# A change to a kernel

A Trainium2 kernel in raw Bass. Each change is traced through the code before it is run; then its result is given, and at the end why.

## The inputs

From the reference program:

~~~python
D_MODEL = 1024
BATCH = 1
SEQ = 512
DEPTH = 2
DEC_BATCH = 8
DEC_SEQ = 1
PAST_LEN = 512
PAGE_SIZE = 128
N_EVEN = (DEPTH + 1) // 2
N_ODD = DEPTH // 2
POOL_WIDTH = D_MODEL // 2
POOL_WINDOWS = (2, 4, 8, 16)
POOL_GROUP = POOL_WIDTH // len(POOL_WINDOWS)
POOL_BUF = max(POOL_WINDOWS) - 1
DIFF_HEADS = 4
DIFF_HALF = 64
DIFF_HEAD_DIM = 2 * DIFF_HALF
DIFF_WIDTH = DIFF_HEADS * DIFF_HEAD_DIM
Q_BLOCK = 128
EVEN_IN = POOL_WIDTH + 3 * DIFF_WIDTH
EVEN_MIX = POOL_WIDTH + DIFF_WIDTH
REL_BUCKETS = 32
REL_MAX_DIST = 128
GDN_HEADS = 8
GDN_DK = 128
GDN_DV = 128
GDN_CONV = 4
GDN_CHUNK = 64
GDN_QKV = GDN_HEADS * (2 * GDN_DK + GDN_DV)
ODD_IN = GDN_QKV + GDN_HEADS * GDN_DV + 2 * GDN_HEADS
D_FF = -(-8 * D_MODEL // (3 * 256)) * 256
EPS = 1e-6
kernel_name = 'hybrid_pool_diffattn_gdn_decode_step'
~~~

The reference program's inputs, by name, type and shape:

~~~text
x_prompt: float32 [1, 512, 1024]
x_sample: float32 [8, 1, 1024]
cache_k: float32 [40, 1, 128, 4, 128]
cache_v: float32 [40, 1, 128, 4, 128]
page_table: int32 [8, 4]
state_pool: float32 [1, 8, 15, 512]
state_conv: float32 [1, 8, 3, 3072]
state_delta: float32 [1, 8, 8, 128, 128]
norm_mix: float32 [2, 1024]
norm_ffn: float32 [2, 1024]
norm_final: float32 [1024]
rel_bias: float32 [32, 4]
w_in_even: float32 [1, 1024, 2048]
pool_w: float32 [1, 4, 128, 128]
pool_scale: float32 [1, 512]
lambda_q1: float32 [1, 64]
lambda_k1: float32 [1, 64]
lambda_q2: float32 [1, 64]
lambda_k2: float32 [1, 64]
subln_w: float32 [1, 128]
w_out_even: float32 [1, 1024, 1024]
w_in_odd: float32 [1, 1024, 4112]
conv_w: float32 [1, 4, 3072]
a_log: float32 [1, 8]
dt_bias: float32 [1, 8]
o_norm: float32 [1, 128]
w_out_odd: float32 [1, 1024, 1024]
w_gate_up: float32 [2, 1024, 5632]
w_down: float32 [2, 2816, 1024]
~~~

## The kernel

This version passes the check below. Parts that the changes do not touch are left out, as marked.

~~~python
import concourse.bass as bass
from concourse import mybir
from contextlib import ExitStack
D, SEQ, NDEC, PAST, PAGE = 1024, 512, 8, 512, 128
T = SEQ + NDEC
CH = T // 2
KD = D // 128
H0, HALF = 4, 64
PW = (2, 4, 8, 16)
DFF = 2816
KF = DFF // 128
HG = 8
ORDER0 = (2, 4, 6, 3, 5, 7, 1, 0)
TILE0 = [2 * u + n for u in ORDER0 for n in range(2)]
GROUPS = TILE0[12:]
TILE_AT = {0: 6, 1: 7, 2: 8, 4: 9, 5: 10, 6: 11, 8: 12, 9: 13, 10: 14, 12: 15}
SPLIT_AT = {0: 4, 2: 5, 5: 6, 8: 7, 10: 8}
# ... lines 18 to 24 stand in the diff
LAM0 = 0.2
NEG = -1e30
NB = 640
# ... lines 28 to 31 left out
PHASES = (("in0", 8, 2, KD * 256), ("out0", 4, 2, KD * 256), ("gu0", 22, 2, KD * 256), ("dn0", 8, 1, UNIT),
          ("in1", 16, 2, KD * 256), ("out1", 4, 2, KD * 256), ("gu1", 22, 2, KD * 256), ("dn1", 8, 1, UNIT))
FIRST_UNIT, FIRST_TILE, WORDS = {}, {}, []
_u = _t = 0
for _n, _c, _j, _w in PHASES:
    FIRST_UNIT[_n], FIRST_TILE[_n] = _u, _t
# ... lines 38 to 51 stand in the diff
                 pool_w, pool_state, conv_state, delta_state, rel_tab, onehot, lam_vec, sel64, invcnt, masks,
                 o_y, o_k, o_v, o_pp, o_ps, o_ct, o_cs, o_dp, o_ds):
    f32, f16, i32 = mybir.dt.float32, mybir.dt.float16, mybir.dt.int32
    ALU, ACT, AX = mybir.AluOpType, mybir.ActivationFunctionType, mybir.AxisListType
    MUL, ADD, SUB, MAX, MIN = ALU.mult, ALU.add, ALU.subtract, ALU.max, ALU.min
    ctx = ExitStack()
    with ctx:
# ... lines 59 to 72 left out
        ident = sb("ident", [128, 128])
        ones = sb("ones", [128, 128])
# ... lines 75 to 80 left out
        P = ctx.enter_context(nc.psum_tensor("P", [128, 8, 512], f32))
        pm = [P[:, 2 * j:2 * j + 2, 0:CH] for j in range(2)]
        stat = P[:, 4:6, 0:CH]
        def carver():
            at = [0]
# ... lines 86 to 112 left out
        NKV = 3
# ... lines 114 to 157 left out
        msk = a2(6 * 128).rearrange("p (m n) -> p m n", m=6)
        rows = a2(T)
        tokm = a2(4 * 40).rearrange("p (c n) -> p c n", c=4)
        selb = a2(2 * 128).rearrange("p (m n) -> p m n", m=2)
# ... lines 162 to 167 left out
        d4, kd4 = a2(4), a2(4)
        dS = a2(2 * 1024).rearrange("p (s n) -> p s n", s=2)
        um = a2(512)
        krow, urow = a2(128), a2(128)
        kpad, upadd = a2(64), a2(64)
        od, t8, qkp = a2(8), a2(8), a2(8)
        qkpad, kqr = a2(256), a2(256)
        ud = upadd.rearrange("p (t x) -> p t x", t=2)[:, :, 0:4]
        kd2 = kpad.rearrange("p (t x) -> p t x", t=2)[:, :, 0:4]
        pick = a2(4)
# ... lines 178 to 184 stand in the diff
        wabf = rest[:, 4 * T:4 * T + 320]
        wabh, wabl = (rest[:, 4 * T + 320 + 160 * i:4 * T + 480 + 160 * i].bitcast(f16).rearrange(
            "p (k n) -> p k n", k=KD) for i in range(2))
# ... lines 188 to 230 left out
        conv_done, tail_done, convd_done, csilu = (sem("conv_done"), sem("tail_done"), sem("convd_done"),
                                                   sem("csilu"))
# ... lines 233 to 235 left out
        S = {n: head_done[e] for e, tiles in HEAD_TILES.items() for n in tiles}
        def G(name, n):
            e = next(e for e, tiles in HEAD_TILES.items() if name in tiles)
            at = [i for i, t in enumerate(HEAD_TILES[e]) if t == name]
            h, i = divmod(n - 1, len(at))
            return head_done[e], len(HEAD_TILES[e]) * h + at[i] + 1
        st_in = [sem(f"st_in{i}") for i in range(2)]
        st_out = [sem(f"st_out{i}") for i in range(2)]
        dprep, kqt_ps, kqs_ps, du, du_ps, krow_s, urow_s, um_s, outer_ps, sdec, snew, zsilu = (
            sem("dprep"), sem("kqt_ps"), sem("kqs_ps"), sem("du"), sem("du_ps"), sem("krow_s"),
            sem("urow_s"), sem("um_s"), sem("outer_ps"), sem("sdec"), sem("snew"), sem("zsilu"))
        o1sq, o1stat, o1ln, o1rs, yo, yz, m1_hi, m1_lo = (sem("o1sq"), sem("o1stat"), sem("o1ln"), sem("o1rs"),
                                                          sem("yo"), sem("yz"), sem("m1_hi"), sem("m1_lo"))
        block = ctx.enter_context(nc.Block())
        def bh(i):
# ... lines 251 to 260 stand in the diff
        def _(sp):
            def weights(src, u, j, index, words):
                if not isinstance(u, int) or u >= 2:
                    sp.wait_ge(hi_ready, u - 1)
                    sp.wait_ge(lo_ready, u - 1)
                sp.dma_start(stage[:, j, 0:words], src[index].rearrange("a p n -> (a p) n")
                             if not isinstance(index, int) else src[index]).then_inc(w_in[j], 16)
            def stream(src, name, skip=0, until=None):
                base = FIRST_UNIT[name]
                n, words = [(c, w) for a, c, _, w in PHASES if a == name][0]
                with sp.Fori(skip // 2, (until or n) // 2) as i:
                    for j in range(2):
                        weights(src, base + 2 * i + j, j, bass.ds(2 * i + j, 1), words)
            def load_kv(n):
                src, b, s = (cache_k, n, n % NKV) if n < NDEC else (cache_v, n - NDEC, n % NKV)
# ... lines 276 to 387 left out
        def _(pool):
            steps = [0]
            def link(ins):
                steps[0] += 1
                ins.then_inc(pool_step, 1)
                pool.wait_ge(pool_step, steps[0])
            link(nc.gpsimd.memset(ident[:, :], 0.0))
            link(nc.gpsimd.affine_select(out=ident[:, :], in_=ident[:, :], compare_op=ALU.not_equal, fill=1.0, base=0,
                                         pattern=[[-1, 128]], channel_multiplier=1))
# ... lines 397 to 415 left out
            def sum_squares(b, n=KD):
                for k in range(n):
                    pool.wait_ge(sq_ready, KD * b + k + 1)
                    if k == 0:
                        pool.wait_ge(stat_ready, b)
                        ins = nc.gpsimd.tensor_copy(ssq[:, :], sq[:, 0, :])
                    else:
                        ins = nc.gpsimd.tensor_tensor(ssq[:, :], ssq[:, :], sq[:, k % 2, :], ADD)
# ... lines 424 to 431 left out
            for i, g in enumerate(GROUPS):
                w = PW[g]
                pool.wait_ge(pm_free, 12 + i + 1)
                src = upad[:, g, 0:16 + SEQ]
                for l in range(g + 1):
                    s, lo = 1 << l, (2 << l) - 1
                    dst = win[:, l % 2, :]
                    link(nc.gpsimd.tensor_tensor(dst[:, lo:], src[:, lo:], src[:, lo - s:16 + SEQ - s], ADD))
                    src = dst
# ... lines 441 to 448 left out
                nc.gpsimd.tensor_tensor(dT[:, SEQ:T], dT[:, SEQ:T], ext[:, g, :, 15], SUB).then_inc(d_ready, 1)
            sum_squares(1)
            def ffn_up(layer):
                name = f"gu{layer}"
                def body(i):
# ... lines 454 to 459 left out
                    for j in range(2):
                        pool.wait_ge(f_hi, f + j + 1)
                        nc.gpsimd.tensor_tensor(fl[:, bass.ds(2 * i + j, 1), :], gu[:, j:j + 1, :],
                                                fh[:, bass.ds(2 * i + j, 1), :], SUB).then_inc(f_lo, 1)
# ... lines 464 to 470 left out
            nc.gpsimd.memset(kpad, 0.0)
            nc.gpsimd.memset(qkpad, 0.0)
            nc.gpsimd.memset(upadd, 0.0)
            link(nc.gpsimd.tensor_tensor(pick[0:36, :], ident[0:36, 0:4], ident[0:36, 32:36], ADD))
            nc.gpsimd.memset(pre[:, :, 0:3], 0.0).then_inc(l1_free, 1)
            nc.gpsimd.memset(g3[0:72, :], 0.0)
# ... lines 477 to 483 stand in the diff
                pool.wait_ge(pm_free, FIRST_TILE["in1"] + 4 * h + kind + 1)
                nc.gpsimd.tensor_copy(tail[:, 8 * kind + h, :], pre[:, (3 * h + kind) % 2, SEQ:SEQ + 11]
                                      ).then_inc(tail_done, 1)
            def decode_conv(h, kinds):
                n = len(kinds)
                pool.wait_ge(tail_done, 3 * h + kinds[-1] + 1)
                a = slice(8 * kinds[0] + h, 8 * kinds[-1] + h + 1, 8)
                link(nc.gpsimd.tensor_copy(cext[:, a, :, 3], tail[:, a, 3:11]))
                dst = qkvc[:, h % 2, kinds[0]:kinds[-1] + 1, SEQ:]
                for i in range(4):
                    wt = cw[:, i, a].unsqueeze(2).to_broadcast([128, n, NDEC])
                    link(nc.gpsimd.tensor_tensor(dst if i == 0 else ctmp[:, 0:n, :], cext[:, a, :, i], wt, MUL))
# ... lines 496 to 498 left out
            def square_q(h):
                pool.wait_ge(csilu, 3 * h + 1)
# ... lines 501 to 508 left out
            def square_k(h):
                pool.wait_ge(csilu, 3 * h + 2)
# ... lines 511 to 532 left out
            def gate_lo(h):
                pool.wait_ge(m1_hi, h + 1)
                nc.gpsimd.tensor_tensor(ml1[:, h, :], yn1, mh1[:, h, :], SUB).then_inc(m1_lo, 1)
            def two(ap):
# ... lines 537 to 555 left out
            def four(ap):
                return ap.rearrange("p (c n) -> p c n", c=4)
            def mask(i):
                return msk[:, i, :].unsqueeze(1).to_broadcast([128, 4, 128])
            for h in range(HG):
# ... lines 561 to 563 left out
                if h >= 1:
                    pool.wait_ge(kqs_ps, h)
                nc.gpsimd.tensor_copy(kd2, two(k[:, SEQ:]))
                nc.gpsimd.tensor_copy(qkpad.rearrange("p (b x) -> p b x", b=NDEC)[:, :, 0:2],
                                      qkvc[:, h % 2, 0:2, SEQ:].rearrange("p m b -> p b m"))
                nc.gpsimd.tensor_tensor(qkp, q[:, SEQ:], k[:, SEQ:], MUL).then_inc(dprep, 1)
                pool.wait_ge(*G("gam", h + 1))
# ... lines 571 to 578 stand in the diff
                    gate_pieces()
                pool.wait_ge(*G("qk_ps", h + 1))
                nc.gpsimd.tensor_tensor(q[:, 0:SEQ], q[:, 0:SEQ], gamB, MUL).then_inc(S["qd"], 1)
# ... lines 582 to 585 left out
                pool.wait_ge(kqs_ps, h + 1)
                pool.wait_ge(*G("gd", h + 1))
                v = dS[:, h % 2, :].rearrange("p (b n) -> p b n", b=NDEC)
                nc.gpsimd.tensor_tensor(v, v, gD[:, h, :].unsqueeze(2).to_broadcast([128, NDEC, 128]), MUL
# ... lines 590 to 603 left out
        def _(act):
            def split_hi(u, j, words):
                act.wait_ge(w_in[j], 16)
                nc.scalar.activation(wh[:, j, 0:words], stage[:, j, 0:words], ACT.Copy, scale=WS).then_inc(hi_ready, 1)
            def next_split(name, i, j):
                base, per = FIRST_UNIT[name], [p for a, _, p, _ in PHASES if a == name][0]
# ... lines 610 to 612 left out
                act.wait_ge(w_in[j], 16 * (base // 2 + i + 2))
# ... lines 614 to 619 left out
            def norm_tile(b, k, name):
                act.wait_ge(pm_free, FIRST_TILE[name] + k + 1)
                if b < 4:
                    nc.scalar.activation(zh[:, k, :], hT[:, k, :], ACT.Copy,
                                         scale=par[:, NORM[b] + k:NORM[b] + k + 1]).then_inc(z_hi, 1)
# ... lines 625 to 699 left out
            def pool_hi(i):
                act.wait_ge(pool_ps, i + 1)
                nc.scalar.activation(paired(mh[:, GROUPS[i], :]), P[:, 0:2, 0:CH], ACT.Copy,
                                     scale=par[:, P_POOL + GROUPS[i]:P_POOL + GROUPS[i] + 1]).then_inc(m_hi, 1)
# ... lines 704 to 719 left out
            for s in range(16):
# ... lines 721 to 733 left out
                if s == 9:
# ... lines 735 to 737 left out
                    for g in range(NPG):
                        ins = nc.scalar.activation(
# ... lines 740 to 820 left out
            def silu_z(h):
                act.wait_ge(pm_free, FIRST_TILE["in1"] + 4 * h + 4)
                nc.scalar.activation(sz[:, h % 2, :], sz[:, h % 2, :], ACT.Silu).then_inc(zsilu, 1)
            def silu_v(h):
                act.wait_ge(convd_done, 2 * h + 2)
                act.wait_ge(conv_done, 12 * h + 12)
                nc.scalar.activation(qkvc[:, h % 2, 2, :], qkvc[:, h % 2, 2, :], ACT.Silu).then_inc(csilu, 1)
# ... lines 828 to 833 left out
            def head_factor(h):
# ... lines 835 to 839 left out
                nc.scalar.activation(ors1, ors1, ACT.Exp, scale=-0.5).then_inc(o1rs, 1)
            def head_hi(h):
                act.wait_ge(yz, h + 1)
                nc.scalar.activation(mh1[:, h, :], yn1, ACT.Copy).then_inc(m1_hi, 1)
# ... lines 844 to 848 left out
            nc.scalar.activation(tokm, P[:, 6, 0:160].rearrange("p (c n) -> p c n", c=4), ACT.Copy
                                 ).then_inc(tok_done, 1)
            def evac(dst, bank, ready, name, h):
                act.wait_ge(*G(ready, h + 1))
                nc.scalar.activation(dst, P[:, bank, :], ACT.Copy).then_inc(S[name], 1)
            for h in range(HG):
                p, n = h + 1, h - 1
                act.wait_ge(*G("gb_ps", h + 1))
                nc.scalar.activation(gamB, P[:, 2, :], ACT.Exp).then_inc(S["gam"], 1)
                nc.scalar.activation(gD[:, h, :], P[:, 7, 0:8], ACT.Exp).then_inc(S["gd"], 1)
# ... lines 859 to 868 stand in the diff
                for c in range(4):
# ... lines 870 to 904 stand in the diff
                    act.wait_ge(*G("u_ps", 4 * h + c + 1))
                    nc.scalar.activation(nf_u[:, c * 128:(c + 1) * 128], P[:, 6, c * 128:(c + 1) * 128], ACT.Copy
                                         ).then_inc(S["u"], 1)
# ... lines 908 to 911 left out
                if p < HG:
                    act.wait_ge(*G("o_ps", h + 1))
                    if h >= 2:
                        act.wait_ge(yo, h - 1)
                    nc.scalar.activation(oh1[:, h % 2, 0:SEQ], P[:, 7, :], ACT.Copy).then_inc(S["o"], 1)
                    head_square(h)
                else:
# ... lines 919 to 921 left out
                    act.wait_ge(*G("o_ps", h + 1))
# ... lines 923 to 934 left out
            for c in range(2):
# ... lines 936 to 938 left out
                nc.scalar.activation(yf[:, KD - 1, cs], hT[:, KD - 1, cs], ACT.Copy,
                                     scale=par[:, P_FIN + KD - 1:P_FIN + KD]).then_inc(yf_half, 1)
# ... lines 941 to 945 left out
        def _(dve):
            steps = [0]
            def link(ins):
                steps[0] += 1
                ins.then_inc(dve_step, 1)
                dve.wait_ge(dve_step, steps[0])
# ... lines 952 to 955 left out
            def next_split(name, i, j):
                base = FIRST_UNIT[name]
# ... lines 958 to 966 left out
            for q in range(4):
# ... lines 968 to 973 left out
                for k in ((1,), (2,), (), (3, 4, 5, 6, 7))[q]:
                    dve.wait_ge(sq_ready, k + 1)
                    ins = nc.vector.tensor_tensor(ssq[:, :], sq8[:, 0, :] if k == 1 else ssq[:, :], sq8[:, k, :], ADD)
# ... lines 977 to 1084 left out
            def head_scale(h):
                dve.wait_ge(ors_ready, h + 1)
                nc.vector.scalar_tensor_tensor(out=oT[:, h, 0:SEQ], in0=oT[:, h, 0:SEQ], scalar=subw,
                                               in1=ors[h % 2], op0=MUL, op1=MUL).then_inc(yn_ready, 1)
# ... lines 1089 to 1176 left out
            def leave(h, kind):
                t = FIRST_TILE["in1"] + 4 * h + kind
                acc = pm[kind % 2] if h == 0 else pm[0]
                dve.wait_ge(mm_done, t + 1)
                if kind == 3:
                    if h >= 2:
                        dve.wait_ge(yz, h - 1)
                    dst = sz[:, h % 2, :]
                else:
                    e = 3 * h + kind
                    if e >= 2:
                        dve.wait_ge(tail_done, e - 1)
                    dst = pre[:, e % 2, 3:3 + T]
                nc.vector.tensor_tensor(paired(dst), acc, paired(rstd[:, :]), MUL).then_inc(pm_free, 1)
# ... lines 1191 to 1196 left out
            def convolve(h, kind, i):
                a, e = 8 * kind + h, 3 * h + kind
                x, c = pre[:, e % 2, :], qkvc[:, h % 2, kind, 0:SEQ]
                if i == 0:
                    dve.wait_ge(pm_free, FIRST_TILE["in1"] + 4 * h + kind + 1)
                    ins = nc.vector.tensor_scalar(c, x[:, 0:SEQ], cw[:, 0, a:a + 1], None, MUL)
                else:
                    dve.wait_ge(conv_done, 4 * e + i)
                    ins = nc.vector.scalar_tensor_tensor(out=c, in0=x[:, i:i + SEQ], scalar=cw[:, i, a:a + 1], in1=c,
                                                         op0=MUL, op1=ADD)
                ins.then_inc(conv_done, 1)
# ... lines 1208 to 1218 left out
            nc.vector.tensor_tensor(rowt[0:8, 1, :], rowt[0:8, 3, :], rowt[0:8, 2, :], SUB).then_inc(ab_step, 1)
# ... lines 1220 to 1225 left out
            for c in range(4):
                nc.vector.tensor_tensor_scan(rows[0:8, c * 128:(c + 1) * 128], ones[0:8, :],
                                             rowt[0:8, 2, c * 128:(c + 1) * 128], 0.0, MUL, ADD)
            nc.vector.tensor_copy(rows[0:8, SEQ:], rowt[0:8, 2, SEQ:]).then_inc(rows_ready, 1)
            leave(0, 2)
            leave(0, 3)
            def split_quarter(u, j, c):
                q = slice(c * UQ, (c + 1) * UQ)
                dve.wait_ge(hi_ready, u + 1)
                ins = nc.vector.scalar_tensor_tensor(out=wl[:, j, q], in0=stage[:, j, q], scalar=WS,
                                                     in1=wh[:, j, q], op0=MUL, op1=SUB)
                if c == 3:
                    ins.then_inc(lo_ready, 1)
            def four(ap):
# ... lines 1240 to 1248 stand in the diff
                    dve.wait_ge(m1_lo, h)
                nc.vector.scalar_tensor_tensor(out=yn1, in0=oh1[:, h % 2, :], scalar=par[:, P_ONORM:P_ONORM + 1],
                                               in1=ors1, op0=MUL, op1=MUL).then_inc(yo, 1)
            def two(ap):
                return ap.rearrange("p (t x) -> p t x", t=2)
            def decode_update(h):
                dve.wait_ge(kqt_ps, h + 1)
                dve.wait_ge(krow_s, h + 1)
                dve.wait_ge(csilu, 3 * h + 3)
                kqS = P[:, 4, 0:256].rearrange("p (b x) -> p b x", b=NDEC)
                g = gD[:, h, :]
                nc.vector.tensor_tensor(od, kqS[:, :, 0], g, MUL)
                link(nc.vector.tensor_tensor(t8, kqS[:, :, 1], g, MUL))
                link(nc.vector.tensor_tensor(t8, qkvc[:, h % 2, 2, SEQ:], t8, SUB))
                link(nc.vector.tensor_tensor(ud, two(t8), two(bD[:, h, :]), MUL))
                link(nc.vector.tensor_tensor(two(t8), ud, two(P[:, 4, 256:264]), MUL))
                nc.vector.tensor_tensor(oh1[:, h % 2, SEQ:], od, t8, ADD).then_inc(du, 1)
            def decode_rows(h):
                dve.wait_ge(urow_s, h + 1)
                nc.vector.tensor_tensor(um[0:36, :].rearrange("p (b n) -> p b n", b=4),
                                        urow[0:36, :].unsqueeze(1).to_broadcast([36, 4, 128]),
                                        pick[0:36, :].unsqueeze(2).to_broadcast([36, 4, 128]), MUL
                                        ).then_inc(um_s, 1)
            def decode_state(h):
# ... lines 1273 to 1275 left out
                nc.vector.tensor_tensor(v, P[:, 4:6, :], v, ADD).then_inc(snew, 1)
            def add_query(h):
                dve.wait_ge(o1sq, h + 1)
                dve.wait_ge(nqq, h + 1)
                nc.vector.scalar_tensor_tensor(out=ssq[:, :], in0=qq[h % 2], scalar=EPS * 128 * 128, in1=ssq[:, :],
                                               op0=MUL, op1=ADD).then_inc(o1sum, 1)
            def gate_pieces():
                dve.wait_ge(rows_p, 1)
                for i, t in enumerate(bf40):
                    nc.vector.tensor_copy(g3[32 * i:32 * i + 8, :], t[0:8, :])
                    ins = nc.vector.tensor_copy(b3[32 * i:32 * i + 8, :], t[32:40, :])
                ins.then_inc(rows3, 1)
            dve.wait_ge(tok_done, 1)
            for h in range(HG):
                p, n = h + 1, h - 1
                k = qkvc[:, h % 2, 1, 0:SEQ]
                dve.wait_ge(*G("gd", h + 1))
                for c in range(4):
                    nc.vector.scalar_tensor_tensor(out=et[:, c * 128:(c + 1) * 128], in0=P[:, 2, c * 128:(c + 1) * 128],
                                                   scalar=tokm[:, c, h:h + 1], in1=msk[:, 1, :], op0=SUB, op1=MIN)
                nc.vector.tensor_tensor(d4, P[:, 2, :].rearrange("p (c n) -> p c n", c=4)[:, :, 127],
                                        tokm[:, :, h], SUB).then_inc(S["ex"], 1)
                nc.vector.tensor_copy(bD[:, h, :], P[:, 7, 8:16]).then_inc(S["bd"], 1)
                dve.wait_ge(nq, h + 1)
                nc.vector.tensor_tensor(kbg_w, P[:, 3, :], k, MUL).then_inc(S["kb"], 1)
                convolve(h, 2, 0)
                convolve(h, 2, 1)
                dve.wait_ge(*G("et", h + 1))
# ... lines 1304 to 1359 stand in the diff
                if h == 0:
                    gate_pieces()
                for c in range(4):
                    cc = slice(c * 128, (c + 1) * 128)
                    if c > 0:
                        dve.wait_ge(*G("ws_ps", 3 * h + c))
                        nc.vector.tensor_tensor(bV[:, cc], bV[:, cc], P[:, 2, cc], SUB).then_inc(S["r"], 1)
                        if p < HG and c == 1:
                            split_quarter(FIRST_UNIT["in1"] + 2 * p + 2, 0, 1)
                            split_quarter(FIRST_UNIT["in1"] + 2 * p + 2, 0, 2)
                        if p < HG and c == 2:
                            split_quarter(FIRST_UNIT["in1"] + 2 * p + 2, 0, 3)
                    dve.wait_ge(*G("ds_ps", 4 * h + c + 1))
                    dst = sall[:, h, :] if c == 3 else sping[:, c % 2, :]
                    if c == 0:
                        nc.vector.tensor_copy(dst, P[:, 3, cc]).then_inc(S["s"], 1)
                        if p < HG:
                            split_quarter(FIRST_UNIT["in1"] + 2 * p + 2, 0, 0)
                    else:
                        dve.wait_ge(*G("s", 4 * h + c))
                        nc.vector.scalar_tensor_tensor(out=dst, in0=sping[:, (c - 1) % 2, :],
                                                       scalar=gamB[:, c * 128 + 127:c * 128 + 128], in1=P[:, 3, cc],
                                                       op0=MUL, op1=ADD).then_inc(S["s"], 1)
# ... lines 1383 to 1423 left out
        def _(pe):
# ... lines 1425 to 1436 left out
            def unit(name, i, j, xh, xl, ready=None, between=None):
                base, per, words = FIRST_UNIT[name], *[(p, w) for a, _, p, w in PHASES if a == name][0]
# ... lines 1439 to 1458 left out
            def phase_in_two(name, xh, xl, early, done, mid, ready):
                base, t = FIRST_UNIT[name], FIRST_TILE[name]
# ... lines 1461 to 1648 left out
                def ready(k):
                    if k < 4:
                        pe.wait_ge(m_lo, GROUPS.index(k) + 1)
                    else:
                        pe.wait_ge(n_lo, 5 if k == 7 else 4)
# ... lines 1654 to 1771 left out
            def chunks(bank, lhs, rhs, name):
                for c in range(4):
                    cc = slice(c * 128, (c + 1) * 128)
                    mm = nc.tensor.matmul(P[:, bank, cc], lhs[:, cc], rhs[:, cc], start=True, stop=True)
                mm.then_inc(S[name], 1)
            def turn(bank, src, name):
                for c in range(4):
                    cc = slice(c * 128, (c + 1) * 128)
                    mm = nc.tensor.transpose(P[:, bank, cc], src[:, cc], ident[:, :])
                mm.then_inc(S[name], 1)
            def ready(h, *names):
                for n in names:
                    pe.wait_ge(*G(n, h + 1))
# ... lines 1785 to 1801 left out
            def output_part(k):
                if k == 0:
                    pe.wait_ge(hi_ready, FIRST_UNIT["out1"] + 1)
                    pe.wait_ge(lo_ready, FIRST_UNIT["out1"] + 1)
# ... lines 1806 to 1810 left out
            for h in range(HG):
                q, k, v = (qkvc[:, h % 2, i, 0:SEQ] for i in range(3))
                done, calls = [0], [0]
                def fill(n):
                    first = 28 if h == HG - 1 else 0
                    last = 28 if h == HG - 2 else 32
                    for part in range(first + done[0], min(first + done[0] + n, last)):
                        project_part(min(h + 1, HG - 1), part)
                        done[0] += 1
                    if h == HG - 1 and done[0] >= 4:
                        calls[0] += 1
                        if calls[0] in OUT1_CALLS:
                            output_part(OUT1_CALLS.index(calls[0]))
# ... lines 1824 to 1826 left out
                if h == 0:
                    for m in range(2):
                        nc.tensor.matmul(P[:, 2 + m, :], selb[0:40, m, :], rows[0:40, 0:SEQ], start=True, stop=True)
                    for m in range(2):
                        mm = nc.tensor.matmul(P[:, 7, 8 * m:8 * m + 8], selb[0:40, m, :], rows[0:40, SEQ:],
                                              start=True, stop=True)
                else:
# ... lines 1834 to 1836 left out
                        nc.tensor.matmul(P[:, 2 + m, :], sel3[0:72, h % 2, :], t[0:72, 0:SEQ], start=True, stop=True)
                    ready(h - 1, "o")
                    for m, t in enumerate((g3, b3)):
# ... lines 1840 to 1846 stand in the diff
                pe.wait_ge(nq, h + 1)
                ready(h, "kb")
# ... lines 1849 to 1921 stand in the diff
                pseudo_values(0)
                pe.wait_ge(urow_s, h + 1)
                pe.wait_ge(um_s, h + 1)
# ... lines 1925 to 1928 left out
                for c in range(4):
                    cc = slice(c * 128, (c + 1) * 128)
                    s_prev = sping[:, (c - 1) % 2, :]
                    if c == 1:
                        ready(h, "kbg", "qd")
                    if c > 0:
                        pe.wait_ge(*G("s", 4 * h + c))
                        nc.tensor.matmul(P[:, 2, cc], kbg_w[:, cc], s_prev, start=True, stop=True
                                         ).then_inc(S["ws_ps"], 1)
# ... lines 1938 to 1949 left out
                    nc.tensor.matmul(P[:, 3, cc], Kd[:, cc], nf_u[:, cc], start=True, stop=True
                                     ).then_inc(S["ds_ps"], 1)
# ... lines 1952 to 1956 left out
                mm.then_inc(S["o_ps"], 1)
# ... lines 1958 to 1987 left out
NORM = (P_MIX, P_FFN, P_MIX + 8, P_FFN + 8)
# ... lines 1989 to 2070 left out
~~~

## The check

Each version is built for the chip and then run in the instruction-level simulator with its race detector on. The run must end, and the outputs must be finite and agree with the reference within bounds. A version can fail by a data race, a semaphore race, a deadlock, NaN or inf, wrong values, a read of memory that it has not written, or a refusal by the build. The simulator fills memory that was never written with NaN and refuses most reads of bytes that still belong to an earlier tile.

## Change 1, to the kernel above

~~~diff
--- before.py
+++ after.py
@@ -18,7 +18,7 @@
 WEIGHTS_FIRST = (3, 9, 11, 14)
 STRIP_BANK = (6, 4, 0, 4)
 POOL_AT = (11, 13, 14, 15)
-OUT1_CALLS = (2, 3, 4, 5, 6, 8, 10)
+OUT1_CALLS = (3, 4, 5, 6, 7, 9, 11)
 NPG = PAST // PAGE
 WS = 64.0
 EPS = 1e-6
@@ -38,14 +38,13 @@
     _u, _t = _u + _c, _t + _c * _j
     WORDS += [_w] * _c
 UNITS = _u
+LEVELS = 6
 HEAD_TILES = {
-    "pe": ["gb_ps", "kk_ps", "qk_ps", "n_ps", "tk_ps", "d2_ps", "dt2_ps", "y2_ps", "d4_ps", "dt4_ps", "y3_ps", "tv_ps",
-           "d8_ps", "y4_ps"] + ["x_ps", "z_ps", "v_ps"] * 3 + ["u_ps", "ds_ps"] + ["ws_ps", "u_ps", "ds_ps"] * 3 +
-          ["o_ps"],
-    "act": ["gam", "gd", "et", "kd4", "nf", "kd", "d2", "d4", "dt4", "d8", "bv", "x", "x", "x"] + ["u"] * 4 + ["o"],
-    "dve": ["ex", "bd", "kb", "nt", "dt", "d", "at", "y1", "dt2", "y2", "y3", "xt"] + ["z", "xt"] * 3 +
-           ["s"] + ["r", "s"] * 3,
-    "pool": ["selb", "kbg", "om", "om", "om", "qd"],
+    "pe": ["gb_ps", "kk_ps", "qk_ps", "n_ps", "tk_ps"] + ["z_ps", "x_ps", "v_ps"] * 4 + ["z_ps", "tv_ps", "x_ps", "v_ps"] +
+          ["z_ps", "x_ps", "v_ps"] + ["u_ps", "ds_ps"] + ["ws_ps", "u_ps", "ds_ps"] * 3 + ["o_ps"],
+    "act": ["gam", "gd", "et", "kd4", "yi", "nf", "kd"] + ["ye", "x"] * 4 + ["ye", "bv", "x", "ye", "x"] + ["u"] * 4 + ["o"],
+    "dve": ["ex", "bd", "kb", "nt", "xt", "at"] + ["z", "xt"] * LEVELS + ["s"] + ["r", "s"] * 3,
+    "pool": ["selb", "kbg"] + ["om"] * LEVELS + ["qd"],
 }
 P_MIX, P_FFN, P_FIN, P_POOL, P_SUB, P_ONORM, P_N = 0, 16, 32, 40, 44, 45, 46
 def hybrid_trunk(nc, xT, w_in0, w_out0, w_gu, w_dn, w_in1, w_out1, params, convw, wab, gates, cache_k, cache_v, pages,
@@ -178,7 +177,10 @@
         ctmp = a2(24).rearrange("p (a b) -> p a b", a=3)
         (et, nf_u, gamB, kbg_w, nt_z, At, dd, ddt, off1, off2, off3, d2_8, dt2_x, ya, yb, Kd, Kp, bV) = (
             rest[:, i * 512:(i + 1) * 512] for i in range(18))
-        offs = (off1, off2, off3)
+        offs = [(off1, off2, off3)[l // 2][:, 256 * (l % 2):256 * (l % 2) + 256] for l in range(LEVELS)]
+        ye = ya[:, 0:256]
+        lmask = dd[:, 0:64 * LEVELS].rearrange("p (l n) -> p l n", l=LEVELS)
+        pmask = dd[:, 64 * LEVELS:64 * LEVELS + 64]
         bf40 = [t.bitcast(mybir.dt.bfloat16) for t in (yn1[:, 0:260], yn1[:, 260:520], ors1[:, 0:260])]
         left = oh1[:, 1, :]
         rowt = rest[:, 0:4 * T].rearrange("p (s t) -> p s t", s=4)
@@ -251,10 +253,13 @@
             return divmod(i, H0)
         def apad_slots(g):
             return bass.AP(tensor=apad[g].tensor, offset=apad[g].offset, ap=[apad[g].ap[0], [36, NDEC], [1, H0]])
+        def early(l, ap):
+            return ap.rearrange("p (b two s) -> p b two s", two=2, s=2 << l)[:, :, 0, :]
         def late(l, ap):
-            return ap.rearrange("p (b two s) -> p b two s", two=2, s=16 << l)[:, :, 1, :]
+            return ap.rearrange("p (b two s) -> p b two s", two=2, s=2 << l)[:, :, 1, :]
+        v_out = P[:, 5:7, 384:512]
         def packed(l, ap):
-            return ap.rearrange("p (b s) -> p b s", s=16 << l)
+            return ap.rearrange("p (b s) -> p b s", s=2 << l)
         def paired(ap):
             return ap.rearrange("p (c n) -> p c n", c=2)
         @block.sync
@@ -477,7 +482,16 @@
             nc.gpsimd.memset(b3[0:72, :], 0.0)
             pool.wait_ge(l1_in, 16 * 5)
             nc.gpsimd.tensor_scalar(msk[:, 1, :], msk[:, 0, :], 1.0, -NEG, SUB, MUL)
-            nc.gpsimd.tensor_tensor(msk[:, 2, :], msk[:, 2, :], ident[:, :], SUB)
+            for l in range(LEVELS):
+                lm, s2 = packed(l, lmask[:, l, :]), 4 << l
+                link(nc.gpsimd.affine_select(out=lm, in_=ones[:, 0:64].rearrange("p (b s) -> p b s", s=2 << l),
+                                             compare_op=ALU.is_ge, fill=0.0, base=-(2 << l),
+                                             pattern=[[-s2, 32 >> l], [0, 2 << l]], channel_multiplier=1))
+                link(nc.gpsimd.affine_select(out=lm, in_=lm, compare_op=ALU.is_ge, fill=0.0, base=s2 - 1,
+                                             pattern=[[s2, 32 >> l], [0, 2 << l]], channel_multiplier=-1))
+            link(nc.gpsimd.memset(pmask, 0.0))
+            link(nc.gpsimd.affine_select(out=pmask, in_=pmask, compare_op=ALU.not_equal, fill=-1.0, base=0,
+                                         pattern=[[-2, 64]], channel_multiplier=1))
             link(nc.gpsimd.tensor_tensor(pick3[0:72, :], ident[0:72, 0:8], ident[0:72, 32:40], ADD))
             link(nc.gpsimd.tensor_tensor(pick3[0:72, :], pick3[0:72, :], ident[0:72, 64:72], ADD))
             def tail_of(h, kind):
@@ -571,8 +585,12 @@
                 pool.wait_ge(*G("kk_ps", h + 1))
                 nc.gpsimd.tensor_tensor(kbg_w, kbg_w, gamB, MUL).then_inc(S["kbg"], 1)
                 pool.wait_ge(*G("nf", h + 1))
-                for l in range(3):
-                    nc.gpsimd.tensor_tensor(four(offs[l]), four(nf_u), mask(3 + l), MUL).then_inc(S["om"], 1)
+                for l in range(LEVELS):
+                    nc.gpsimd.tensor_tensor(
+                        offs[l].rearrange("p (c b s) -> p c b s", c=4, s=2 << l),
+                        nf_u.rearrange("p (c b two s) -> p c b two s", c=4, two=2, s=2 << l)[:, :, :, 0, :],
+                        packed(l, lmask[:, l, :]).unsqueeze(1).to_broadcast([128, 4, 32 >> l, 2 << l]),
+                        MUL).then_inc(S["om"], 1)
                 if n >= 0:
                     gate_out(n)
                 else:
@@ -859,10 +877,12 @@
                 act.wait_ge(*G("ex", h + 1))
                 nc.scalar.activation(et, et, ACT.Exp).then_inc(S["et"], 1)
                 nc.scalar.activation(kd4, d4, ACT.Exp).then_inc(S["kd4"], 1)
+                nc.scalar.activation(yb.rearrange("p (c n) -> p c n", c=4),
+                                     ident[:, :].unsqueeze(1).to_broadcast([128, 4, 128]), ACT.Copy
+                                     ).then_inc(S["yi"], 1)
                 next_split("in1", h, 1)
                 if n >= 0:
                     head_factor(n)
-                act.wait_ge(*G("d", h + 1))
                 evac(nf_u, 3, "n_ps", "nf", h)
                 act.wait_ge(*G("tk_ps", h + 1))
                 act.wait_ge(*G("kd4", h + 1))
@@ -870,35 +890,34 @@
                     ins = nc.scalar.activation(Kd[:, c * 128:(c + 1) * 128], P[:, 5, c * 128:(c + 1) * 128], ACT.Copy,
                                                scale=kd4[:, c:c + 1])
                 ins.then_inc(S["kd"], 1)
-                evac(d2_8, 2, "d2_ps", "d2", h)
-                act.preload_act_table(ACT.Silu)
-                silu_z(h)
-                silu_v(h)
-                evac(dd, 3, "d4_ps", "d4", h)
-                act.wait_ge(*G("y1", h + 1))
-                evac(ddt, 7, "dt4_ps", "dt4", h)
-                evac(d2_8, 6, "d8_ps", "d8", h)
-                act.wait_ge(*G("tv_ps", h + 1))
-                for c in range(4):
-                    ins = nc.scalar.activation(bV[:, c * 128:(c + 1) * 128], P[:, 5, c * 128:(c + 1) * 128], ACT.Copy,
-                                               scale=tokm[:, c, 32 + h:33 + h])
-                ins.then_inc(S["bv"], 1)
-                if n >= 0:
-                    head_hi(n)
-                for l in range(3):
-                    act.wait_ge(*G("x_ps", 3 * h + l + 1))
-                    nc.scalar.activation(dt2_x, P[:, 5, :], ACT.Copy).then_inc(S["x"], 1)
+                for l in range(LEVELS):
+                    act.wait_ge(*G("xt", (LEVELS + 1) * h + l + 1))
+                    nc.scalar.activation(packed(l, ye), early(l, yb), ACT.Copy).then_inc(S["ye"], 1)
+                    if l == 4:
+                        act.wait_ge(*G("tv_ps", h + 1))
+                        for c in range(4):
+                            ins = nc.scalar.activation(bV[:, c * 128:(c + 1) * 128], P[:, 3, c * 128:(c + 1) * 128],
+                                                       ACT.Copy, scale=tokm[:, c, 32 + h:33 + h])
+                        ins.then_inc(S["bv"], 1)
+                    act.wait_ge(*G("x_ps", LEVELS * h + l + 1))
+                    nc.scalar.activation(dt2_x[:, 0:256], P[:, 5, 0:256], ACT.Copy).then_inc(S["x"], 1)
                     if l == 0:
+                        act.preload_act_table(ACT.Silu)
+                        silu_z(h)
+                        silu_v(h)
+                    if l == 1:
                         act.wait_ge(kqs_ps, h + 1)
                         nc.scalar.activation(kqr, P[:, 4, 0:256], ACT.Copy)
                         if h >= 1:
                             act.wait_ge(outer_ps, h)
                         nc.scalar.activation(krow[0:36, :], P[0:36, 4, 264:392], ACT.Copy).then_inc(krow_s, 1)
+                    if l == 2 and n >= 0:
+                        head_hi(n)
+                    if l == 5:
+                        act.wait_ge(du_ps, h + 1)
+                        nc.scalar.activation(urow[0:36, :], P[0:36, 4, 264:392], ACT.Copy).then_inc(urow_s, 1)
                         if p < HG:
                             next_split("in1", p, 0)
-                    if l == 1:
-                        act.wait_ge(du_ps, h + 1)
-                        nc.scalar.activation(urow[0:36, :], P[0:36, 4, 264:392], ACT.Copy).then_inc(urow_s, 1)
                 if p < HG:
                     silu_qk(p)
                 for c in range(4):
@@ -1240,9 +1259,12 @@
                 return ap.rearrange("p (c n) -> p c n", c=4)
             def mask(i):
                 return msk[:, i, :].unsqueeze(1).to_broadcast([128, 4, 128])
-            def add(dst, bank, src, ready, name, count):
-                dve.wait_ge(*G(ready, count))
-                nc.vector.tensor_tensor(dst, P[:, bank, :], src, ADD).then_inc(S[name], 1)
+            def odd(ap):
+                return ap.rearrange("p (c b two) -> p c b two", c=4, two=2)[:, :, :, 1]
+            odd_ident = ident[:, :].rearrange("p (b two) -> p b two", two=2)[:, :, 1].unsqueeze(1).to_broadcast(
+                [128, 4, 64])
+            def late_rows(l, r):
+                return yb.rearrange("p (m r g two s) -> p m r g two s", m=2, r=2, two=2, s=2 << l)[:, :, r, :, 1, :]
             def head_scale(h):
                 dve.wait_ge(o1rs, h + 1)
                 if h >= 1:
@@ -1304,56 +1326,56 @@
                 dve.wait_ge(*G("kk_ps", h + 1))
                 nc.vector.tensor_tensor(nt_z, P[:, 6, :], et, MUL).then_inc(S["nt"], 1)
                 dve.wait_ge(*G("nt", h + 1))
-                nc.vector.tensor_tensor(four(ddt), four(nt_z), mask(2), MUL).then_inc(S["dt"], 1)
-                if p == HG:
-                    leave(h, 3)
-                dve.wait_ge(*G("n_ps", h + 1))
-                nc.vector.tensor_tensor(four(dd), four(P[:, 3, :]), mask(2), MUL).then_inc(S["d"], 1)
+                dve.wait_ge(*G("yi", h + 1))
+                link(nc.vector.tensor_tensor(odd(yb), odd(nt_z), pmask.unsqueeze(1).to_broadcast([128, 4, 64]), MUL))
+                nc.vector.tensor_tensor(odd(yb), odd(yb), odd_ident, ADD).then_inc(S["xt"], 1)
                 dve.wait_ge(*G("qk_ps", h + 1))
                 nc.vector.tensor_tensor(At, P[:, 7, :], et, MUL).then_inc(S["at"], 1)
-                dve.wait_ge(*G("dt", h + 1))
-                nc.vector.scalar_tensor_tensor(out=four(ya), in0=four(ddt), scalar=-1.0,
-                                               in1=ident[:, :].unsqueeze(1).to_broadcast([128, 4, 128]),
-                                               op0=MUL, op1=ADD).then_inc(S["y1"], 1)
+                convolve(h, 2, 2)
+                convolve(h, 2, 3)
                 if p < HG:
                     leave(p, 0)
-                if n >= 0:
-                    head_scale(n)
-                convolve(h, 2, 2)
-                dve.wait_ge(*G("dt2_ps", h + 1))
-                nc.vector.tensor_copy(dt2_x, P[:, 6, :]).then_inc(S["dt2"], 1)
-                convolve(h, 2, 3)
-                dve.wait_ge(*G("y1", h + 1))
-                add(yb, 2, ya, "y2_ps", "y2", h + 1)
-                for c in range(4):
-                    split_quarter(FIRST_UNIT["in1"] + 2 * h + 3, 1, c)
-                dve.wait_ge(*G("y2", h + 1))
-                add(ya, 4, yb, "y3_ps", "y3", h + 1)
-                if p < HG:
-                    convolve(p, 0, 0)
-                    convolve(p, 0, 1)
-                    convolve(p, 0, 2)
-                dve.wait_ge(*G("y3", h + 1))
-                add(yb, 3, ya, "y4_ps", "xt", h + 1)
-                if p < HG:
-                    leave(p, 1)
-                for l in range(3):
-                    dve.wait_ge(*G("z_ps", 3 * h + l + 1))
-                    nc.vector.tensor_copy(nt_z[:, 0:256], P[:, 7, 0:256]).then_inc(S["z"], 1)
-                    if p < HG:
-                        if l == 0:
-                            convolve(p, 0, 3)
-                        convolve(p, 1, (0, 1, 3)[l])
-                    dve.wait_ge(*G("xt", 4 * h + l + 1))
-                    dve.wait_ge(*G("v_ps", 3 * h + l + 1))
-                    nc.vector.tensor_tensor(late(l, yb), late(l, yb), packed(l, P[:, 6, 0:256]), SUB
-                                            ).then_inc(S["xt"], 1)
+                else:
+                    leave(h, 3)
+                for l in range(LEVELS):
+                    dve.wait_ge(*G("z_ps", LEVELS * h + l + 1))
+                    nc.vector.tensor_copy(nt_z[:, 0:128], P[:, 7, 0:128]).then_inc(S["z"], 1)
+                    if l == 0 and n >= 0:
+                        head_scale(n)
+                    if l == 1:
+                        split_quarter(FIRST_UNIT["in1"] + 2 * h + 3, 1, 2)
+                    if l == 2 and p < HG:
+                        convolve(p, 0, 0)
+                    if l == 3:
+                        decode_update(h)
+                    if l == 4 and p < HG:
+                        convolve(p, 0, 2)
+                    if l == 5:
+                        decode_rows(h)
+                        if p < HG:
+                            convolve(p, 1, 0)
+                    dve.wait_ge(*G("xt", (LEVELS + 1) * h + l + 1))
+                    dve.wait_ge(*G("v_ps", LEVELS * h + l + 1))
+                    for r in range(2):
+                        y = late_rows(l, r)
+                        ins = nc.vector.tensor_tensor(
+                            y, y, v_out[:, r, :].rearrange("p (m g s) -> p m g s", m=2, s=2 << l), SUB)
+                    ins.then_inc(S["xt"], 1)
                     if l == 0:
-                        decode_update(h)
-                    elif l == 1:
-                        if p < HG:
-                            convolve(p, 1, 2)
-                        decode_rows(h)
+                        split_quarter(FIRST_UNIT["in1"] + 2 * h + 3, 1, 0)
+                        split_quarter(FIRST_UNIT["in1"] + 2 * h + 3, 1, 1)
+                    if l == 1:
+                        split_quarter(FIRST_UNIT["in1"] + 2 * h + 3, 1, 3)
+                    if l == 2 and p < HG:
+                        convolve(p, 0, 1)
+                    if l == 3 and p < HG:
+                        leave(p, 1)
+                    if l == 4 and p < HG:
+                        convolve(p, 0, 3)
+                    if l == 5 and p < HG:
+                        convolve(p, 1, 1)
+                        convolve(p, 1, 2)
+                        convolve(p, 1, 3)
                 if p < HG:
                     leave(p, 2)
                 decode_state(h)
@@ -1840,7 +1862,7 @@
                         mm = nc.tensor.matmul(P[:, 7, 8 * m:8 * m + 8], sel3[0:72, h % 2, :], t[0:72, SEQ:],
                                               start=True, stop=True)
                 mm.then_inc(S["gb_ps"], 1)
-                fill(3)
+                fill(4)
                 if h >= 1:
                     pe.wait_ge(nln, h + 1)
                     stat_head(h - 1)
@@ -1849,73 +1871,65 @@
                 chunks(6, k, kbg_w, "kk_ps")
                 ready(h, "gd", "bd")
                 chunks(7, k, q, "qk_ps")
-                fill(1)
+                fill(2)
                 ready(h, "nt")
                 turn(3, nt_z, "n_ps")
-                fill(4)
+                fill(2)
                 if h >= 1:
                     pe.wait_ge(o1ln, h)
                 else:
                     pe.wait_ge(nln, 1)
                 turn(5, k, "tk_ps")
-                ready(h, "d", "dt", "gam")
-                chunks(2, ddt, dd, "d2_ps")
-                fill(3)
-                ready(h, "d2")
-                turn(6, d2_8, "dt2_ps")
-                ready(h, "y1")
-                chunks(2, d2_8, ya, "y2_ps")
-                ready(h, "dt2", "nf")
-                chunks(3, dt2_x, d2_8, "d4_ps")
-                fill(3)
-                ready(h, "d4", "at")
-                turn(7, dd, "dt4_ps")
-                ready(h, "y2")
-                chunks(4, dd, yb, "y3_ps")
-                ready(h, "kd")
-                pe.wait_ge(csilu, 3 * h + 3)
-                turn(5, v, "tv_ps")
-                ready(h, "dt4")
-                chunks(6, ddt, dd, "d8_ps")
-                fill(2)
-                ready(h, "d8", "y3")
-                chunks(3, d2_8, ya, "y4_ps")
-                pe.wait_ge(st_in[h % 2], 16 * (h // 2 + 1))
-                pe.wait_ge(dprep, h + 1)
-                for b in range(NDEC):
-                    i, t = divmod(b, 4)
-                    nc.tensor.matmul(P[32 * t:32 * t + 32, 4, 128 * i:128 * i + 128], qkpad[:, 32 * b:32 * b + 32],
-                                     dS[:, h % 2, b * 128:(b + 1) * 128], start=True, stop=True)
-                nc.tensor.matmul(P[:, 4, 256:264], ones[:, :], qkp, start=True, stop=True)
-                nc.tensor.transpose(P[0:36, 4, 264:392], kpad[:, 0:36], ident[:, :]).then_inc(kqs_ps, 1)
-                ready(h, "bv")
-                for l in range(3):
-                    pe.wait_ge(*G("xt", 4 * h + l + 1))
-                    turn(5, yb, "x_ps")
-                    pe.wait_ge(*G("om", 3 * h + l + 1))
-                    for c in range(4):
-                        cc = slice(c * 128, (c + 1) * 128)
-                        mm = nc.tensor.matmul(packed(l, P[:, 7, c * 64:(c + 1) * 64]), offs[l][:, cc],
-                                              late(l, yb[:, cc]), start=True, stop=True)
-                    mm.then_inc(S["z_ps"], 1)
-                    fill(1 if l == 2 else 2)
-                    pe.wait_ge(*G("x", 3 * h + l + 1))
-                    pe.wait_ge(*G("z", 3 * h + l + 1))
-                    for c in range(4):
-                        mm = nc.tensor.matmul(P[:, 6, c * 64:(c + 1) * 64], dt2_x[:, c * 128:(c + 1) * 128],
-                                              nt_z[:, c * 64:(c + 1) * 64], start=True, stop=True)
-                    mm.then_inc(S["v_ps"], 1)
-                    fill(1)
+                ready(h, "kd", "at")
+                def between(l):
                     if l == 0:
+                        pe.wait_ge(st_in[h % 2], 16 * (h // 2 + 1))
+                        pe.wait_ge(dprep, h + 1)
+                        for b in range(NDEC):
+                            i, t = divmod(b, 4)
+                            nc.tensor.matmul(P[32 * t:32 * t + 32, 4, 128 * i:128 * i + 128],
+                                             qkpad[:, 32 * b:32 * b + 32], dS[:, h % 2, b * 128:(b + 1) * 128],
+                                             start=True, stop=True)
+                        nc.tensor.matmul(P[:, 4, 256:264], ones[:, :], qkp, start=True, stop=True)
+                        nc.tensor.transpose(P[0:36, 4, 264:392], kpad[:, 0:36], ident[:, :]).then_inc(kqs_ps, 1)
+                    if l == 2:
                         pe.wait_ge(krow_s, h + 1)
                         for i in range(2):
                             mm = nc.tensor.transpose(P[:, 4, 128 * i:128 * i + 128], kqr[:, 128 * i:128 * i + 128],
                                                      ident[:, :])
                         mm.then_inc(kqt_ps, 1)
-                    if l == 1:
+                    if l == 4:
+                        pe.wait_ge(csilu, 3 * h + 3)
+                        turn(3, v, "tv_ps")
+                    if l == 5:
                         pe.wait_ge(du, h + 1)
                         nc.tensor.transpose(P[0:36, 4, 264:392], upadd[:, 0:36], ident[:, :]).then_inc(du_ps, 1)
-                pe.wait_ge(*G("xt", 4 * h + 4))
+                def level(l):
+                    pe.wait_ge(*G("xt", (LEVELS + 1) * h + l + 1))
+                    pe.wait_ge(*G("om", LEVELS * h + l + 1))
+                    for c in range(4):
+                        r, m = slice(64 * (c % 2), 64 * (c % 2) + 64), c // 2
+                        mm = nc.tensor.matmul(packed(l, P[r, 7, 64 * m:64 * m + 64]), offs[l][:, c * 64:(c + 1) * 64],
+                                              late(l, yb[:, c * 128:(c + 1) * 128]), start=True, stop=True)
+                    mm.then_inc(S["z_ps"], 1)
+                    between(l)
+                    pe.wait_ge(*G("ye", LEVELS * h + l + 1))
+                    for m in range(2):
+                        mm = nc.tensor.transpose(P[:, 5, 128 * m:128 * m + 128], ye[:, 128 * m:128 * m + 128], ident[:, :])
+                    mm.then_inc(S["x_ps"], 1)
+                    fill((1, 1, 1, 2, 1, 2)[l])
+                    pe.wait_ge(*G("x", LEVELS * h + l + 1))
+                    pe.wait_ge(*G("z", LEVELS * h + l + 1))
+                    for c in range(4):
+                        r, m = slice(64 * (c % 2), 64 * (c % 2) + 64), c // 2
+                        mm = nc.tensor.matmul(v_out[:, c % 2, 64 * m:64 * m + 64], dt2_x[r, 128 * m:128 * m + 128],
+                                              nt_z[r, 64 * m:64 * m + 64], start=True, stop=True)
+                    mm.then_inc(S["v_ps"], 1)
+                for l in range(LEVELS):
+                    level(l)
+                    fill((2, 1, 1, 1, 1, 4)[l])
+                pe.wait_ge(*G("xt", (LEVELS + 1) * (h + 1)))
+                ready(h, "bv")
                 def pseudo_values(c):
                     cc = slice(c * 128, (c + 1) * 128)
                     nc.tensor.matmul(P[:, 6, cc], yb[:, cc], bV[:, cc], start=True, stop=True).then_inc(S["u_ps"], 1)
~~~

### Trace

1. Hunks in order.
- `OUT1_CALLS` moves to (3,4,5,6,7,9,11).
- `LEVELS = 6`; `HEAD_TILES` is rewritten for pe, act, dve and pool.
- `offs` becomes six 256-column slices of off1..off3. `ye` is ya[:, 0:256]; `lmask` and `pmask` lie in dd (384 + 64 columns).
- `early`, `late` and `packed` use s = 2<<l. `v_out` is P[:, 5:7, 384:512].
- Pool builds the masks with linked affine_selects, then six `om` products per head.
- ACT writes the identity into yb (`yi`) and runs six ye/x evacuations. The silu, kqr/krow, urow and bV copies move.
- DVE seeds yb and runs six z/xt levels, with leave, convolve, split and decode work moved among them.
- PE drops the d2..y4 chain. `level(l)` uses banks 7, 5 and 6; `fill` arguments change.

2. Do the `HEAD_TILES` orders match issue order?
- PE: gb, kk, qk, n, tk, then z, x, v per level, with `turn(3, v, "tv_ps")` in `between(4)` after z and before x. The list has [z,tv,x,v] fifth.
- ACT: gam, gd, et, kd4, yi, nf, kd, ye/x, with bv between ye and x at l=4.
- DVE: ex, bd, kb, nt, xt, at, then z/xt. There are 7 xt per head, and waits use `(LEVELS + 1) * h + l + 1`. At h=1, l=0 that is 8, the seed of head 1.
- Pool: selb, kbg, six om, qd. Counts agree.

3. Seed and masks. The blocks grow 2, 4, ..., 64, and six merges reach 128. `odd(yb)` takes nt_z times pmask, which holds -1 at partition 2b for odd column 2b+1, then adds the odd identity. `lmask` keeps partitions from s to 2s-1 of each 2s block. At l=0, base -2 and +3 keep partitions 2 and 3 of each 4. Pool links these writes before its own products. dd is no longer written by the solver. These values close.

4. PSUM writes. The z matmuls have M=64 and start at partition 0 or 64 of bank 7: different column tiles on disjoint partitions. The v matmuls have K=64 in row tiles 0 and 64. The Trainium skill's PSUM page says different row tiles may not access one bank at once. `v_out[:, c % 2, ...]` sends row tile 0 to bank 5 and row tile 64 to bank 6, so that pair closes. Bank 5 is also read by ACT for x, but `pe.wait_ge(*G("x", ...))` stands before v. The next transpose into bank 5 follows ye, which follows the xt that consumed v.

5. Decode chain.
- kqs is issued at PE l=0, krow at ACT l=1, kqt at PE l=2.
- `decode_update` is at DVE l=3 and du_ps at PE l=5.
- urow follows the x copy at ACT l=5. `decode_rows` waits for it at DVE l=5 after z.
- x_ps(5) and du_ps precede PE's l=5 inner fill, so this chain needs nothing that DVE still withholds.
- silu_v waits for `conv_done` 12h+12, supplied by `convolve(h, 2, 3)` before the levels. No cycle here.

6. Projection fills against `leave`. For h >= 1, `acc = pm[0]`, so all four tiles of head p use banks 0 and 1. A tile can start only once the preceding one has been read out by `leave`, which increments pm_free. There are 32 parts for 4 tiles with KD = 8. The body of `project_part` is left out, so is the mapping 8 parts per tile? Old issue order tests it:
- 3+1+4 = 8 parts precede d2, and `leave(p, 0)` sits nearby.
- 3+3+2 = 8 more precede y4, and `leave(p, 1)` comes immediately after DVE waits for y4_ps.
- 3+3+2 = 8 more fill the three levels, and `leave(p, 2)` follows.

Any unseen earlier fill would have made old part 16 precede y4 while its release followed y4. The passing order supports zero earlier parts and boundaries at 8, 16 and 24.

7. New first stretch at h=0, p=1: `fill(4)`, `fill(2)`, `fill(2)` issue parts 0..7. DVE's `leave(p, 0)` comes after at, before z of l=0, and needs nothing later from PE. Part 8 can therefore start at the l=0 inner fill. This boundary closes.

8. New levels, from `fill((1, 1, 1, 2, 1, 2)[l])` before v and `fill((2, 1, 1, 1, 1, 4)[l])` after:
- l=0: inner part 8; outer parts 9, 10.
- l=1: inner 11; outer 12.
- l=2: inner 13; outer 14.
- l=3: inner 15 and 16.

Part 15 ends tile (p,1). Part 16 opens tile (p,2) in the same pm[0], so it needs the pm_free increment from `leave(p, 1)`.

9. Where is that increment? In DVE's l=3 trip the order is the z copy, `decode_update(h)`, `dve.wait_ge(*G("v_ps", LEVELS * h + l + 1))`, the late-row subtraction, then `if l == 3 and p < HG: leave(p, 1)`. At h=0 the wait is for v_ps number 4. PE issues that v group only after the inner fill returns. PE's queue therefore stops at part 16, waiting for `leave(1, 1)`, while DVE stops before that leave, waiting for v_ps number 4. Neither wait can be met.

10. Could another accumulator save part 16? `leave(1, 1)` and `leave(1, 2)` both evaluate `acc` to pm[0], because h is 1. Banks 2 and 3 hold the gate rows and later ws and state. No alternate bank exists. Could weights stop PE sooner? Unit 2h+3 has quarters 0 and 1 split after l=0, quarter 2 inside l=1 and quarter 3 after l=1, so lo_ready for part 16 is available on DVE's side. The pm_free cycle remains.

11. Last boundary: after l=3 inner, 17 parts are counted. Outer 1, l=4 1+1 and l=5 inner 2 bring the total to 22. The last fill(4) issues 22..25, crossing part 24 after v_ps(5); `leave(p, 2)` needs v_ps(5) and part 23, and nothing that PE issues later. That boundary would close. For h=7, `fill(4)` finishes parts 28..31, and `leave(7, 3)` precedes z, so the output calls begin at call 3 without this cycle.

12. Weighing: table order, masks, banks and decode order close. The crossing at l=3 is met on the first head, on any schedule, because both queues are in order. The dependence on an unprinted pm_free wait in `project_part` is the one reservation. Without such a wait, the restart of pm[0] would race with `leave(p, 1)`. The forecast is a deadlock between PE and DVE at h=0, l=3.

Verdict before the run: it deadlocks (chance of passing: 10 in 100).

### Result

The version deadlocked.

~~~text
DeadlockException: Deadlock detected!
simulate(): machine quiescent with 37 timeline(s) still parked — deadlock:
  core 0 I-1158: parked on SemWait { wait: SyncWait { sync_type: semaphore, id: 120, ant_name: Some("hi_ready"), wait_mode: sem_ge_imm, wait_value: Some(47), wait_reg: None }, receive_overhead_ns: 0 }
  core 0 I-1681: parked on SemWait { wait: SyncWait { sync_type: semaphore, id: 123, ant_name: Some("pm_free"), wait_mode: sem_ge_imm, wait_value: Some(82), wait_reg: None }, receive_overhead_ns: 35 }
  core 0 I-2817: parked on SemWait { wait: SyncWait { sync_type: semaphore, id: 215, ant_name: Some("head_dve"), wait_mode: sem_ge_imm, wait_value: Some(14), wait_reg: None }, receive_overhead_ns: 8 }
[cut]
~~~

## Trying a fix

Step 9 found this: `pm_free` 82 is the count from `leave(1, 1)`, while `head_dve` 14 is head 0's fifth `xt`, likewise withheld. SP likely awaits `hi_ready` 47. The message is cut. Part 16 must follow v group four, so one inner part moves outside.

~~~diff
--- before.py
+++ after.py
@@ -1918,5 +1918,5 @@
                         mm = nc.tensor.transpose(P[:, 5, 128 * m:128 * m + 128], ye[:, 128 * m:128 * m + 128], ident[:, :])
                     mm.then_inc(S["x_ps"], 1)
-                    fill((1, 1, 1, 2, 1, 2)[l])
+                    fill((1, 1, 1, 1, 1, 2)[l])
                     pe.wait_ge(*G("x", LEVELS * h + l + 1))
                     pe.wait_ge(*G("z", LEVELS * h + l + 1))
@@ -1928,5 +1928,5 @@
                 for l in range(LEVELS):
                     level(l)
-                    fill((2, 1, 1, 1, 1, 4)[l])
+                    fill((2, 1, 1, 2, 1, 4)[l])
                 pe.wait_ge(*G("xt", (LEVELS + 1) * (h + 1)))
                 ready(h, "bv")
~~~

Part 15 still precedes the fourth v group, and part 16 now follows it, so DVE can update `yb` and run `leave(p, 1)` before PE needs the bank. Later part numbers and the number of `fill` calls stay the same, so head 7's output calls do not move. Left-out users of `dd`, the output parts' weights, or a race behind the deadlock remain the risk; the printed waits otherwise close. Chance of passing: 82 in 100.

The patched version passed the check.

The run confirms that the deadlock is gone. The patched version was not run on a chip. The patch cures the fault and keeps all six levels; it gives up part 16 as filler ahead of the l=3 `x` and `z` waits. "Part 16 must follow v group four" is too strong: `leave(p, 1)` could instead move above that `v_ps` wait, since part 15 is issued before it. No run tested that.

## Why change 1 failed

The rule is that a producer's in-order queue may not hold, ahead of the result another engine awaits, an instruction that needs a release which that engine issues only after its wait. It comes from the code's order plus in-order queues. The Trainium skill states that matmuls start in program order and VectorE is strict FIFO, so a chip would hang too (not run). Before the change, part 16 came after `y4_ps`, the result awaited before `leave(p, 1)`.

The trace in hindsight. The forecast was right. Steps 8 and 9 decided it and hold. Step 11's count of the fills also holds: the printed calls up to the end of the levels give 8+8+10 = 26 parts in the failing version and 8+7+11 = 26 in the patched one.

Step 6 inferred the mapping of 8 parts to a tile from the old order, and steps 9 and 12 assumed a `pm_free` wait in the left-out `project_part`. The message fits both, though PE's own wait in `project_part` and DVE's own wait for `v_ps` are not among its printed lines. The deadlock does not test step 4's bank claims; the patched version's run supports the banks, masks and decode order in the simulator only.

To carry over. When filler matmuls that reuse one PSUM accumulator are redistributed around a solver's steps, count the parts up to each tile boundary, and check that the release of the previous tile does not sit behind a wait for a result that PE issues after the boundary part.
